# A change to a kernel

A Trainium2 kernel in Tile. Each change is traced through the code before it is run; then its result is given, and at the end why.

## The inputs

From the reference program:

~~~python
D_MODEL = 1024
BATCH = 1
SEQ = 1024
DEPTH = 2
CTX_LEN = 256
GRID_W = 64
N_MIXERS = 3
MIXER_POOL = 0
MIXER_ATTN = 1
MIXER_RET = 2
POOL_WINDOWS = (2, 4, 8, 16)
POOL_GROUP = D_MODEL // 4
ATTN_HEADS = 8
ATTN_KV_HEADS = 2
ATTN_HEAD_DIM = D_MODEL // ATTN_HEADS
ATTN_GROUP = ATTN_HEADS // ATTN_KV_HEADS
Q_BLOCK = 128
ROPE_THETA = 10000.0
RET_HEADS = 4
RET_DK = D_MODEL // RET_HEADS
RET_DV = 2 * D_MODEL // RET_HEADS
RET_CHUNK = 128
D_FF = 2816
CONV_WIDTH = 3
EPS = 1e-6
kernel_name = 'hybrid_pool_gqa_retention_convffn_dit'
_drawn_inputs = setup_inputs
def setup_inputs(seed: int = 0) -> dict:
    key = jax.random.key(seed)
    ks = jax.random.split(key, 22)
    n_pool, n_attn, n_ret = _layer_counts()
    d = D_MODEL
    def nrm(k, shape):
        return jax.random.normal(k, shape, jnp.float32)
    def w(k, shape, fan_in, gain=1.0):
        return nrm(k, shape) * (gain * fan_in ** -0.5)
    def ones_noise(k, shape):
        return 1.0 + 0.05 * nrm(k, shape)
    decay_base = jnp.asarray(np.log(2.0 ** (5 + np.arange(RET_HEADS)) - 1.0).astype(np.float32))
    return {
        'x': nrm(ks[0], (BATCH, SEQ, d)),
        'c': nrm(ks[1], (BATCH, d)),
        'ctx': nrm(ks[2], (BATCH, CTX_LEN, d)),
        'c_ctx': nrm(ks[3], (d,)),
        'ada_w': w(ks[4], (DEPTH, d, 6 * d), d, 0.5),
        'ada_b': 0.01 * nrm(ks[5], (DEPTH, 6 * d)),
        'norm_w': ones_noise(ks[6], (DEPTH, 2, d)),
        'pool_w': w(ks[7], (n_pool, 4, POOL_GROUP, POOL_GROUP), POOL_GROUP),
        'pool_b': 0.01 * nrm(ks[8], (n_pool, d)),
        'pool_scale': ones_noise(ks[9], (n_pool, d)),
        'attn_w_qkv': w(ks[10], (n_attn, d, (ATTN_HEADS + 2 * ATTN_KV_HEADS) * ATTN_HEAD_DIM), d),
        'attn_q_gain': ones_noise(ks[11], (n_attn, ATTN_HEAD_DIM)),
        'attn_k_gain': ones_noise(ks[12], (n_attn, ATTN_HEAD_DIM)),
        'attn_w_o': w(ks[13], (n_attn, ATTN_HEADS * ATTN_HEAD_DIM, d), ATTN_HEADS * ATTN_HEAD_DIM),
        'ret_w_in': w(ks[14], (n_ret, d, 2 * RET_HEADS * RET_DK + 2 * RET_HEADS * RET_DV), d),
        'ret_decay_logit': decay_base[None, None, :] + 0.1 * nrm(ks[15], (n_ret, 2, RET_HEADS)),
        'ret_gn_w': ones_noise(ks[16], (n_ret, RET_HEADS * RET_DV)),
        'ret_w_out': w(ks[17], (n_ret, RET_HEADS * RET_DV, d), RET_HEADS * RET_DV),
        'ffn_w_up': w(ks[18], (DEPTH, d, 2 * D_FF), d),
        'ffn_conv_w': w(ks[19], (DEPTH, CONV_WIDTH, 2 * D_FF), CONV_WIDTH),
        'ffn_conv_b': 0.01 * nrm(ks[20], (DEPTH, 2 * D_FF)),
        'ffn_w_down': w(ks[21], (DEPTH, D_FF, d), D_FF),
    }
def setup_inputs(seed=0):
    import zlib
    import numpy as np
    out = dict(_drawn_inputs(seed))
    spreads = {}
    factors = {'ctx': 8.0,
     'c_ctx': 3.441,
     'ada_b': 3.839,
     'pool_b': 8.0,
     'pool_scale': 3.914,
     'attn_q_gain': 8.0,
     'attn_k_gain': 8.0,
     'ffn_conv_b': 8.0}
    for name, (base, spread) in spreads.items():
        noise = np.random.default_rng([zlib.crc32(name.encode()), seed]).standard_normal(out[name].shape)
        drawn = base * np.exp(spread * noise) if base else spread * noise
        out[name] = __import__('jax').numpy.asarray(drawn.astype(out[name].dtype))
    for name, factor in factors.items():
        out[name] = (out[name] * factor).astype(out[name].dtype)
    return out
~~~

## The kernel

This version passes the check below. Parts that the changes do not touch are left out, as marked.

~~~python
from contextlib import ExitStack
import numpy as np
import concourse.bass as bass
import concourse.tile as tile
from concourse import mybir
from concourse.masks import make_identity
from concourse._compat import with_exitstack
F32 = mybir.dt.float32
F32R = mybir.dt.float32r
AF = mybir.ActivationFunctionType
ALU = mybir.AluOpType
AX = mybir.AxisListType
# ... lines 13 to 22 left out
DFF = 2816
NJ = DFF // P
# ... lines 25 to 47 left out
def _band_table():
# ... lines 49 to 51 left out
    for g, w in enumerate(WINDOWS):
# ... lines 53 to 64 left out
def backbone(ctx: ExitStack, tc: tile.TileContext, io, out: bass.AP):
    nc = tc.nc
    x_in = io["x"].rearrange("b s d -> (b s) d")
    ctx_in = io["ctx"].rearrange("b s d -> (b s) d")
    ada_w = io["ada_w"]
    dram = ctx.enter_context(tc.tile_pool(name="dram", bufs=1, space=DRAM))
    x1_d = dram.tile([TOK, D], F32, name="x1_d")
    x2_d = dram.tile([LAT, D], F32, name="x2_d")
    g0_d = [dram.tile([P, TOK], F32, name=f"g0_d{j}") for j in range(NJ)]
    sg0_d = [dram.tile([2, P, LAT], F32, name=f"sg0_d{f}") for f in range(NJ // 2)]
    tw0_d = [dram.tile([2, P, D], F32, name=f"tw0_d{f}") for f in range(NJ // 2)]
# ... lines 76 to 78 left out
    cp = ctx.enter_context(tc.tile_pool(name="const", bufs=1))
    pp = ctx.enter_context(tc.tile_pool(name="psum", bufs=1, space=PSUM))
# ... lines 81 to 84 left out
    conv = [cp.tile([P, 4, 2 * NJ], F32, name=f"conv{l}") for l in range(2)]
# ... lines 86 to 95 left out
    def at(kb, *shape, r=False):
        n, o = int(np.prod(shape)), int(round(kb * 1024))
        key = o, n, r
        if key not in placed:
            placed[key] = nc.alloc_sbuf_tensor_at(
                f"a{o}_{n}{'r' if r else ''}", [P, n], F32R if r else F32, offset=arena0 + o).ap()
        v = placed[key]
        if len(shape) == 2:
            v = v.rearrange("p (a b) -> p a b", b=shape[1])
        elif len(shape) == 3:
            v = v.rearrange("p (a b c) -> p a b c", b=shape[1], c=shape[2])
        return v
# ... lines 108 to 146 left out
    def on(t, *fns):
        for fn in fns:
# ... lines 149 to 285 left out
    def make_bands():
        o = 0
        for v in (1, 2):
            eng = nc.vector if v == 1 else nc.gpsimd
            eng.tensor_copy(bands[v], bands[0])
            for g, w in enumerate(WINDOWS):
# ... lines 292 to 300 left out
    def window(kt, o, n):
# ... lines 302 to 313 left out
        for q, (i, a, b, sh) in enumerate(parts):
# ... lines 315 to 330 left out
        row_parts(x, at(141, 256, r=True), at(142, 256), gate_t)
# ... lines 332 to 353 left out
    def shift_a():
        nc.gpsimd.memset(zs, 0.0)
        for s in range(2):
            sh = mod[:, 0, 0, s]
            for g, w in enumerate(WINDOWS):
# ... lines 359 to 370 left out
        row_parts(x, at(129, 256, r=True), at(130, 256), bias_t)
# ... lines 372 to 414 left out
    for q, u in enumerate(units0[:5]):
# ... lines 416 to 433 left out
    for n, i in enumerate((0, 1, 8, 9, 2, 3, 4, 5, 6, 7)):
# ... lines 435 to 440 left out
    for n, i in enumerate((8, 9, 0, 1)):
# ... lines 442 to 455 left out
        acts = sorted(acts, key=lambda a: a[0])
# ... lines 457 to 467 left out
    NH2, HC = NJ // 2, 512
    def tt2(o, x, y, op):
        return lambda: nc.vector.tensor_tensor(out=o, in0=x, in1=y, op=op)
    def sums_load(src, dst):
        nc.sync.dma_start(dst.rearrange("p a b -> p (a b)"), src)
    def kept(dst, wa, wb):
        return [lambda q=q, w=w: nc.sync.dma_start(dst[q], w.rearrange("p a b -> p (a b)")) for q, w in enumerate((wa, wb))]
# ... lines 475 to 487 left out
    last = NJ - 1
# ... lines 489 to 493 left out
    t_sp = [(at(o, HK, 512, r=True), lo) for o, lo in
            zip((136, 104, 144, 96), (flo0[0][:, :HK], flo0[512][:, HK:], flo0[512][:, :HK], flo0[0][:, HK:]))]
# ... lines 496 to 499 left out
    sum0 = at(112, 2, HC), at(116, 2, HC)
    PLAIN = ("a11", "a12", "a21", "a22")
    OPS = ("a11", "s2", "a12", "s1", "s3", "s4", "a21", "a22")
    place = {(j, op): slots[((0, 1, 8, 9), (2, 3, 4, 5))[j][n]] for j in range(2) for n, op in enumerate(PLAIN)}
    place.update({(j, op): slots[(8 * (j - 2) + n) % 10] for j in range(2, NJ) for n, op in enumerate(OPS)})
# ... lines 505 to 556 left out
    def conv_ops(l, j, half, dst, src, n):
        cv, f = conv[l], half * NJ + j
# ... lines 559 to 567 left out
    def timed(t, gaps, fns):
        return [(t + g, fn) for g, fn in zip(gaps, fns)]
# ... lines 570 to 633 left out
        nc.scalar.activation(hi, pt[:, 0:n], AF.Identity, scale=sc, bias=sh)
        eng = nc.vector if kt % 2 else nc.gpsimd
        eng.tensor_tensor(out=lo, in0=f, in1=hi.bitcast(F32), op=ALU.subtract)
    def ada_last(k):
        ada_mm(5 * KT + k)
        if k == KT - 1:
            ada_row(at(144, 256))
    def t0_subs(q):
        b11, b21 = feat0[0][:, q], feat0[0][:, HK + q]
        b12, b22 = feat0[512][:, q], feat0[512][:, HK + q]
        for o, x, y in ((b11, b12, b11), (b12, b22, b12), (b22, b22, b11), (b21, b21, b22)):
            nc.vector.tensor_tensor(out=o, in0=x, in1=y, op=ALU.subtract)
    def t0_hi(m):
        nc.scalar.copy(t_sp[m][0], t_f32[m])
    def t0_lo(m):
        nc.vector.tensor_tensor(out=t_sp[m][1], in0=t_f32[m], in1=t_sp[m][0].bitcast(F32), op=ALU.subtract)
    t3 = Ring(bank(b) for b in (1, 3, 5))
    turns = [(0.22, lambda kt=kt: turn_h2(co, kt, t3())) for kt in range(KT)]
    turns += [(0.44, lambda kt=kt, o=o: turn_h2(o, kt, t3())) for o in (0, 512) for kt in range(KT)]
    ada5 = [(0.5, lambda k=k: ada_last(k)) for k in range(KT)]
    ada5_rows = [(0.2, lambda: ada_turn(5, bank(7)[:, 256:512])), (0.1, lambda: to_row(mod[:, 0, 5], 2, 0, bank(7), at(145, P)))]
    pe, end, use = turns[:3], {}, {}
    rest = turns[3:]
    def put(items, j=None, p=None, every=0, also=()):
        also = list(also)
        t0 = span(pe)
        for n, item in enumerate(items):
            pe.append(item)
            if every and rest and n % every == every - 1:
                pe.append(rest.pop(0))
            if also:
                pe.append(also.pop(0))
        t1 = span(pe) + 0.05
        if p is not None:
            end[j, p] = t1
            if j:
                op = STEP[p]
                use[j, op] = min(t0, use.get((j, op), (t0,))[0]), t1
    for p in ("Ga", "Va", "Gb", "Vb"):
        put(step0(0, p), 0, p, every=2)
    put(plain0(0, 0, 0), every=1, also=ada5)
    t_raw = span(pe) + 2
    nothing = (0, lambda: None)
    put(plain0(0, 1, 0), every=2, also=[nothing] * 3 + ada5_rows[:1] + [nothing] * 2 + ada5_rows[1:])
    t_man = span(pe)
    put(plain0(1, 0, 0), every=2)
    assert not rest
    t_lat = span(pe)
    put(plain0(1, 1, 0))
    for half in range(2):
        put(plain0(0, half, 512))
    end0 = span(pe) + 0.05
    for half in range(2):
        put(plain0(1, half, 512))
    end1 = span(pe) + 0.05
    for p in ("Ga", "Va", "Gb", "Vb"):
        put(step0(1, p), 1, p)
    order = [(j, p) for j in range(2, last) for p in (1, 6, 2, "Ga", "Gb", 5, 7, 3, "Va", 4, "Vb")]
    order += [(last, p) for p in (1, 6, 2, "Ga", "Gb", 5, 7, "Va", "Vb", 3, 4)]
    for j, p in order:
        put(step0(j, p), j, p)
    acts = [(1, lambda: rstd_of(4, NLT))] + [(2, lambda i=i: norm2(i, i > 5)) for i in range(4, NLT)]
    acts += [(t_man, lambda: ctx.enter_context(tc.manual_schedule()))]
    acts += [(t_lat + 0.01 * q, lambda q=q: t0_subs(q)) for q in range(HK)]
    acts += [(t_lat + 2 + n, lambda m=m: t0_hi(m)) for n, m in enumerate((1, 0, 2, 3))]
    acts += [(t_lat + 6 + n, lambda m=m: t0_lo(m)) for n, m in enumerate((1, 0, 2, 3))]
    for j, t in ((0, end0), (1, end1)):
        acts += ctx_acts(j, end[j, "Gb"], end[j, "Vb"]) + lat_acts(j, t - 0.7 + 1.3 * j, t - 0.7, t + 4 + 6 * j, 3.8 + 4.5 * j)
    acts += [(t_raw + 0.1 * n, lambda op=op: w0_make(1, op)) for n, op in enumerate(PLAIN)]
    t_made = 0
    for j in range(2, NJ):
        if j < last:
            acts.append((max(t_made, use[j, "a11"][0] - 9) + 0.01, lambda j=j: w0_load(j + 1)))
        for n, op in enumerate(OPS):
            old = [e for e in use if place[e] is place[j, op] and e[0] < j]
            t = max([use[e][1] for e in old] + [use[j, op][0] - 9, t_made + 0.02, end0 + (5 if n > 1 else 0) if j == 2 else 0])
            t_made = t
            acts.append((t, lambda j=j, op=op: w0_make(j, op)))
        made_at = {**(made_at if j > 2 else {}), j: t_made}
    for j in range(2, NJ):
# ... lines 714 to 723 stand in the diff
    PRODUCTS = (1, 6, 2, 7, 5, 4, 3)
    BX, BY = (0, 1, 6, 7), (2, 3, 4, 5)
    BANKS0 = {p: BY if p in (1, 2, 5, 3) else BX for p in PRODUCTS}
    seq0 = [("ctx", f) for f in range(NJ)] + [(p, f) for p in PRODUCTS for f in range(NH2)]
    def units_at(g_d, sg_d, first):
        h = [slice(o, o + HC) for o in (first, HC - first)]
        k = [slice(HC * (q ^ (first > 0)), HC * (q ^ (first > 0)) + HC) for q in range(2)]
        return {1: lambda f: g_d[f][:, h[0]], 2: lambda f: g_d[f + NH2][:, h[0]], 4: lambda f: g_d[f + NH2][:, h[1]],
                6: lambda f: sg_d[f][0][:, k[0]], 7: lambda f: sg_d[f][0][:, k[1]],
                3: lambda f: sg_d[f][1][:, k[0]], 5: lambda f: sg_d[f][1][:, k[1]]}
    def weights_at(w_dn, tw_d):
        a, b = slice(0, HC), slice(HC, D)
        return {1: lambda f: w_dn[f][:, a], 2: lambda f: w_dn[f + NH2][:, a], 3: lambda f: w_dn[f + NH2][:, b],
                5: lambda f: tw_d[f][0][:, a], 7: lambda f: tw_d[f][0][:, b],
                4: lambda f: tw_d[f][1][:, a], 6: lambda f: tw_d[f][1][:, b]}
    G0_AT, W0_AT = units_at(g0_d, sg0_d, HC), weights_at(w_dn0, tw0_d)
    wdc = Ring((at(a, D, r=True), at(b, D, r=True)) for a, b in ((152, 156), (80, 84), (88, 92), (120, 124)))
    gdc_raw = Ring(at(108 + q, CTX) for q in range(4))
    gdc = Ring(hl(136 + 2 * q, CTX) for q in range(4))
    wgd0 = Ring((hl(a, HC), hl(b, HC)) for a, b in ((64, 68), (112, 116), (88, 92), (120, 124), (80, 84)))
    x0_in, t0_out = Ring(at(o, HC) for o in (76, 78, 128, 130)), Ring(at(o, HC) for o in (142, 144))
    g2rows = [at(72, D), at(56, D)]
    d0_raw, d0 = {}, {}
    def d0_load(n, parts=(0, 1)):
        if n < len(seq0):
            p, f = seq0[n]
            ctx_ = p == "ctx"
            if 0 in parts:
                r = raw()
                d0_raw[n] = [r, None] if ctx_ else [r[:, 0:HC], r[:, HC:D]]
                nc.sync.dma_start(d0_raw[n][0], w_dn0[f] if ctx_ else W0_AT[p](f))
            if 1 in parts:
                if ctx_:
                    d0_raw[n][1] = gdc_raw()
                nc.sync.dma_start(d0_raw[n][1], g0_d[f][:, LAT:TOK] if ctx_ else G0_AT[p](f))
    def d0_split(n):
        if n < len(seq0):
            w, u = d0_raw.pop(n)
            ws, gs = (wdc(), gdc()) if seq0[n][0] == "ctx" else wgd0()
            split(*gs, u, nc.vector)
            split(*ws, w)
            d0[n] = ws, gs
    def d0_next(n):
        d0_split(n)
        d0_load(n + 4)
    def d0_item(n, a):
        p, f = seq0[n]
        def mm():
            (wh, wl), (gh, gl) = d0[n]
            if p == "ctx":
                t, c = a // 2 * P, a % 2 * HC
                mm3(bank(BX[a]), gh[:, t : t + P], gl[:, t : t + P], wh[:, c : c + HC], wl[:, c : c + HC], f == 0, f == last, True)
            else:
                mm3(bank(BANKS0[p][a]), gh[:, a * P : (a + 1) * P], gl[:, a * P : (a + 1) * P], wh, wl,
                    p in (1, 6, 5) and f == 0, f == NH2 - 1, True)
        return (T3, mm)
    xin0 = {}
    def x0_get(i, half):
        xin0[i, half] = x0_in()
        nc.sync.dma_start(xin0[i, half], x1_d[i * P : (i + 1) * P, half * HC : (half + 1) * HC])
    def cut0(i, half):
        return tm(i, half * HC, (half + 1) * HC), g2rows[int(i >= NLT)][:, half * HC : (half + 1) * HC]
    def d0_out(i, half, b, add=False):
        v, g2 = cut0(i, half)
        if add:
            nc.vector.tensor_tensor(out=v, in0=bank(b), in1=v, op=ALU.add)
        nc.vector.tensor_tensor(out=v, in0=v if add else bank(b), in1=g2, op=ALU.mult)
        nc.vector.tensor_tensor(out=v, in0=v, in1=xin0[i, half], op=ALU.add)
    def u20_out(i):
        v, g2 = cut0(i, 1)
        nc.vector.tensor_tensor(out=v, in0=v, in1=g2, op=ALU.mult)
        nc.vector.tensor_tensor(out=v, in0=v, in1=xin0[i, 1], op=ALU.add)
    def last0_out(a):
        v, g2 = cut0(4 + a, 1)
        o = t0_out()
        nc.vector.tensor_tensor(out=o, in0=bank(BANKS0[3][a]), in1=g2, op=ALU.mult)
        nc.vector.tensor_tensor(out=v, in0=v, in1=o, op=ALU.add)
    rows = {2: 2, 5: 3}
    accs = [at(32 + 4 * s, D) for s in range(4)] + [at(92, D)]
    arow = [[at(o + 4 * q, D) for q in range(2)] for o in (48, 84)]
# ... lines 804 to 810 left out
    def ada_load(n):
        u, k = ada_list[n]
        nc.sync.dma_start(ada_row1(n), ada_w[1, k * P : (k + 1) * P, u * D : (u + 1) * D])
    def ada_op(n):
        u, k = ada_list[n]
        streams = 2 if u < 2 else 1
        def op(s):
# ... lines 818 to 826 left out
            if s == streams - 1 and n + 2 not in (ADA0, ADA0 + 1, len(ada_list), len(ada_list) + 1):
                ada_load(n + 2)
        return [lambda s=s: op(s) for s in range(streams)]
    def ada_reduce(u):
# ... lines 831 to 834 left out
        def add_up():
            ps = small()[:, 0:256]
            for s, acc in enumerate(av):
# ... lines 838 to 910 left out
    def prep_items(i, banks, on_act=False):
        return [(0.45, lambda hf=hf: prep_b(i, hf, banks(), on_act)) for hf in range(2)]
    mmb = Ring(bank(b) for b in (2, 3, 4, 0, 1))
    def project(i, cg, bank_=None):
        hh, hlo = h1s[i % 2]
        wh, wl = wq[cg]
        qk = qks[i % 2]
        ps = []
        def mm(k):
            if not k:
                ps.append(mmb() if bank_ is None else bank_)
            mm3(ps[0], hh[:, k], hlo[:, k], wh[:, k], wl[:, k], k == 0, k == KT - 1)
        def evac():
            if cg < 2:
                nc.scalar.copy(qk[:, 4 * cg : 4 * cg + 4].rearrange("p h d -> p (h d)"), ps[0])
            else:
                nc.scalar.copy(qk[:, HEADS:NH].rearrange("p h d -> p (h d)"), ps[0][:, 0:256])
                nc.scalar.copy(vlat[:, i] if i < NLT else vc[:, i - NLT], ps[0][:, 256:512])
        return [(T3, lambda k=k: mm(k)) for k in range(KT)] + [(0, evac)]
    def shape_qk(i, which, part):
        lat = i < NLT
        h0, h1 = (0, HEADS) if which == "q" else (HEADS, NH)
        nh = h1 - h0
        qk = qks[i % 2]
        qv, tmp = qk[:, h0:h1], (qtmp7 if i == NLT - 1 and which == "q" else qtmp)[:, h0:h1]
        h_ = hs[:, :, 2 * (i % 2) + (which == "q"), 0:nh]
        if part == 0:
            nc.scalar.activation(tmp, qv, AF.Square)
            nc.vector.tensor_reduce(out=h_[:, 0], in_=tmp, axis=AX.X, op=ALU.add)
            rstd_a(h_[:, 0], HD, h_[:, 2])
            return
        if part == 1:
            rstd_b(h_[:, 0], HD, *(h_[:, q] for q in range(1, 4)))
            (nc.gpsimd if i == NLT - 1 and which == "q" else nc.vector).tensor_tensor(out=qv, in0=qv, in1=h_[:, 2, :, None].broadcast_to([P, nh, HD]), op=ALU.mult)
        eng = nc.gpsimd if which == "q" else nc.vector
        if part == 1:
            eng.tensor_tensor(out=qv, in0=qv, in1=gain[:, int(which == "k"), None].broadcast_to([P, nh, HD]),
                              op=ALU.mult)
            return
        for op in rope_ops(i, which) if lat else ():
            op()
    def rope_ops(i, which):
        late = i == NLT - 1 and which == "q"
        dve = nc.gpsimd if i >= NLT - 2 and which == "q" else nc.vector
        h0, h1 = (0, HEADS) if which == "q" else (HEADS, NH)
        nh = h1 - h0
        qk = qks[i % 2]
        tmp = (qtmp7 if late else qtmp)[:, h0:h1]
        eng = nc.gpsimd if which == "q" else nc.vector
        q4 = qk.rearrange("p h (a u d) -> p h a u d", a=2, u=2)[:, h0:h1]
        x1b, x2b = q4[:, :, :, 0], q4[:, :, :, 1]
        cosv, sinv = (css[i % 2][:, e, None].broadcast_to([P, nh, 64]).rearrange("p h (a d) -> p h a d", a=2)
                      for e in range(2))
        tv = tmp.rearrange("p h d -> p (h d)").rearrange("p (e h a d) -> p e h a d", e=2, a=2, d=32)
        def sines():
            eng.tensor_tensor(out=tv[:, 0], in0=x1b, in1=sinv, op=ALU.mult)
            dve.tensor_tensor(out=tv[:, 1], in0=x2b, in1=sinv, op=ALU.mult)
        def step(x, y, op):
            return lambda: dve.tensor_tensor(out=x, in0=x, in1=y, op=op)
        return [sines, step(x2b, cosv, ALU.mult), step(x1b, cosv, ALU.mult),
                step(x1b, tv[:, 1], ALU.subtract), step(x2b, tv[:, 0], ALU.add)]
    def turn_q(i, banks, halves=(0, 1)):
        for hf in halves:
            pt = banks()
            for q in range(4):
                nc.tensor.transpose(pt[:, q * P : (q + 1) * P], qks[i % 2][:, 4 * hf + q], ident)
            nc.scalar.copy(tm(i, hf * 512, (hf + 1) * 512), pt)
    def turn_k(i, pt=None):
        pt = tp() if pt is None else pt
        for q in range(KVH):
            nc.tensor.transpose(pt[:, q * P : (q + 1) * P], qks[i % 2][:, HEADS + q], ident)
        kv_ = pt[:, 0 : KVH * P].rearrange("p (h t) -> p h t", h=KVH)
        split(kth[:, :, i * P : (i + 1) * P], ktl[:, :, i * P : (i + 1) * P], kv_, nc.vector)
    nc.vector.tensor_scalar(out=gain[:, 0], in0=gain[:, 0], scalar1=HD ** -0.5, scalar2=None, op0=ALU.mult)
    def shape_acts(i, which, *times):
        return [(t, lambda p=p: shape_qk(i, which, p)) for p, t in enumerate(times[: 3 if i < NLT else 2])]
    base = span(pe)
    acts += [(made_at[last - 1 + n // 2] + 0.01 + 0.01 * n, lambda n=n: d0_load(n, (0,))) for n in range(4)]
    acts += [(end[last, 6 + n // 2] + 0.01 * n, lambda n=n: d0_load(n, (1,))) for n in range(4)]
    t = max(end[last, 7] + 0.1, made_at[last] + 0.1)
# ... lines 991 to 997 stand in the diff
    TAIL, ahead_, ndone = 4, 2, {}
    tail_n = len(seq0) - TAIL
    for n, (p, f) in enumerate(seq0[:tail_n]):
        t = span(pe)
        acts.append((t + 2.7 * (n == 1), lambda k=n + ahead_: d0_next(k)))
        if n in (NJ - 1, tail_n - 3):
            acts.append((t + 1.3, lambda k=n + ahead_ + 1: d0_next(k)))
            ahead_ += 1
        if n == tail_n - 2:
            pe += prep_items(8, t01)
        if n == 1:
            pe += [d0_item(q, a) for a2 in range(2) for q in range(2) for a in (2 * a2, 2 * a2 + 1)]
        elif n:
            pe += [d0_item(n, a) for a in range(4)]
        if f == (last if p == "ctx" else NH2 - 1):
            ndone[p] = span(pe)
    pe += prep_items(9, t01)
    tail = span(pe)
    between = [project(8, 2, bank(6)) + prep_items(0, t01), project(9, 2, bank(7)), [], []]
    for a in range(4):
        pe += [d0_item(n, a) for n in range(tail_n, len(seq0))]
        acts.append((span(pe) + 0.05, lambda a=a: last0_out(a)))
        pe += between[a]
    for q in range(4):
        i, half = 8 + q // 2, q % 2
        acts += [(ndone["ctx"] - 8, lambda i=i, half=half: x0_get(i, half)),
                 (ndone["ctx"] + 0.05 + 2.6 * q, lambda i=i, half=half, b=BX[q]: d0_out(i, half, b))]
    for a in range(4):
        lo, hi, d = a, 4 + a, 2.6 * a + 0.05
        acts += [
            (ndone[1] + 0.05, lambda a=a, lo=lo: nc.scalar.copy(tm(lo, 0, HC), bank(BANKS0[1][a]))),
            (ndone[6] + d, lambda a=a, lo=lo, hi=hi: plus(tm(hi, HC, D), bank(BANKS0[6][a]), tm(lo, 0, HC))),
            (ndone[2] - 8, lambda hi=hi: x0_get(hi, 0)),
            (ndone[2] + d, lambda a=a, hi=hi: d0_out(hi, 0, BANKS0[2][a])),
            (ndone[7] + d, lambda a=a, lo=lo: plus(tm(lo, HC, D), bank(BANKS0[7][a]), tm(lo, 0, HC))),
            (ndone[2] + 14, lambda hi=hi: x0_get(hi, 1)),
            (ndone[2] + 18.5 + d / 2, lambda hi=hi: u20_out(hi)),
            (ndone[5] - 8, lambda lo=lo: x0_get(lo, 1)),
            (ndone[5] + d, lambda a=a, lo=lo: d0_out(lo, 1, BANKS0[5][a], True)),
            (ndone[4] - 8, lambda lo=lo: x0_get(lo, 0)),
# ... lines 1038 to 1046 stand in the diff
    acts += [(ndone[4] + 2, lambda: setattr(small, "items", [bank(0), bank(1)]))]
    for u, t in enumerate((ndone[2] + 11, ndone[2] + 13, ndone[4] + 9)):
        acts += [(t + 4.5 * n, fn) for n, fn in enumerate(ada_reduce(u))]
    acts += [(ndone[5] + 2 + 0.1 * q, lambda q=q: wq_load(2, q)) for q in range(4)]
    acts += [(ndone[5] + 14.5 + 8 * q, lambda q=q: wq_split(2, q)) for q in range(4)]
    acts += [(tail - 13, lambda: prep_a(8)), (tail - 10, lambda: prep_s(8)), (tail - 5, lambda: prep_a(9)), (tail - 3, lambda: prep_s(9)),
             (tail + 1, lambda: prep_a(0)), (tail + 4, lambda: prep_s(0)), (tail + 13, lambda: prep_a(1)), (tail + 17, lambda: prep_s(1))]
    acts += [(tail + 0.1 * q, lambda q=q: wq_load(0, q)) for q in range(4)]
    acts += [(tail + 4.5 + 3.6 * q, lambda q=q: (wq_split(0, q), wq_load(1, q))) for q in range(4)]
    base = span(pe)
    acts += [(base + 0.5 + 1.5 * q, lambda q=q: wq_split(1, q, nc.vector if q % 2 else None)) for q in range(4)]
    acts += shape_acts(8, "k", tail + 9.5, tail + 12, 0) + [(base - 3, lambda: rope_in(0))]
    acts += shape_acts(9, "k", base + 0.3, base + 2, 0)
    for i in range(NLT - 1):
        body = project(i, 2)
        if i > 1:
            body += [(0.9, lambda i=i: turn_q(i - 2, tp))]
        if i == 0:
            body.insert(5, (0.2, lambda: turn_k(8)))
        if i == 1:
            body.insert(5, (0.2, lambda: turn_k(0)))
        body += prep_items(i + 1, tp) + project(i, 0)
        if i == 0:
            body += [(0.2, lambda: turn_k(9))]
        body += project(i, 1)
        acts += [(base + 16, lambda i=i: rope_in(i + 1))]
        acts += shape_acts(i, "k", base + (7.5 if i else 5.45), base + 9.5, base + 10)
        if i + 2 < NLT:
            acts += [(base + 7.2, lambda i=i: prep_a(i + 2)), (base + 10.5, lambda i=i: prep_s(i + 2))]
        end = base + span(body)
        acts += shape_acts(i, "q", *(end + 0.1, end + 1.5, end + (13 if i < NLT - 2 else 14)))
        if i:
            body += [(0.2, lambda i=i: turn_k(i))]
        pe += body
        base += span(body)
    NHG = HEADS // KVH
    NU = NLT * KVH
    vh, vl = hl(0, NT, KVH * HD)
    probs = [at(o, TOK) for o in (20, 25, 148, 104, 153, 96, 137, 142, TM + 32)]
    qsp = [(at(30, NHG, P, r=True), at(109, NHG, P, r=True)), (at(TM + 37, NHG, P, r=True), at(101, NHG, P, r=True))]
    qsp1 = hl(32, NHG, P)
    pts = Ring(hl(o, 512) for o in (160, 164, 168, 172))
    ptb = Ring(bank(b) for b in (5, 6))
    woh, wol = hl(32, KT, D)
    woraw = Ring([at(132, D)])
    def q_split(u):
        i, kv = divmod(u, KVH)
        qh, ql = qsp1 if u == 1 else qsp[u % 2]
        split(qh, ql, tm(i, kv * 512, (kv + 1) * 512).rearrange("p (h t) -> p h t", h=NHG))
    def score(u, h):
        i, kv = divmod(u, KVH)
        qh, ql = qsp1 if u == 1 else qsp[u % 2]
        par = h % 2
        parts = ((0, 512), (512, 512), (1024, 256)) if par == 0 else ((256, 512), (768, 512), (0, 256))
        for o, n in parts:
            mm3(psum[:, par * TOK + o : par * TOK + o + n], qh[:, h], ql[:, h],
                kth[:, kv, o : o + n], ktl[:, kv, o : o + n], True, True)
    def soft_max(u, h):
        par = h % 2
        pb, s_ = probs[(4 * u + h) % len(probs)], stt[:, 4 * (u % 2) + h]
        nc.vector.tensor_scalar(out=pb, in0=psum[:, par * TOK : (par + 1) * TOK], scalar1=-1.0, scalar2=None,
                                op0=ALU.mult, op1=ALU.min, accum_out=s_[:, 0:1])
    def soft_exp(u, h):
        pb, s_ = probs[(4 * u + h) % len(probs)], stt[:, 4 * (u % 2) + h]
        nc.scalar.activation(pb, pb, AF.Exp, scale=-1.0, bias=s_[:, 0:1], accum_out=s_[:, 1:2])
    def soft_div(u, h):
        pb, s_ = probs[(4 * u + h) % len(probs)], stt[:, 4 * (u % 2) + h]
        nc.vector.reciprocal(s_[:, 2:3], s_[:, 1:2])
        nc.gpsimd.tensor_scalar(out=pb, in0=pb, scalar1=s_[:, 2:3], scalar2=1.0, op0=ALU.mult, op1=ALU.mult)
    turned = {}
    def turn_p(n):
        u, k = divmod(n, NT)
        pt = ptb()
        for h in range(NHG):
            nc.tensor.transpose(pt[:, h * P : (h + 1) * P], probs[(4 * u + h) % len(probs)][:, k * P : (k + 1) * P], ident)
        turned[n] = pts()
        split(*turned[n], pt, nc.vector)
    def pv(n):
        u, k = divmod(n, NT)
        i, kv = divmod(u, KVH)
# ... lines 1127 to 1144 left out
    for n, e in enumerate(ahead):
# ... lines 1146 to 1150 left out
    acts += shape_acts(i7, "k", base + 5.3, base + 6.5, base + 7)
    acts += [(base + 6, lambda: q_split(0)), (base + 11.5, lambda: q_split(1)), (base + 16.7, lambda: shape_qk(i7, "q", 0))]
    acts += [(base + 18.5, lambda: v_split(8)), (base + 25, lambda: v_split(0, nc.vector)), (base + 27.5, lambda: v_split(2, nc.vector))]
# ... lines 1154 to 1169 left out
    for q in range(2):
        ada_load(ADA0 + q)
    def ada_add(n):
        nc.gpsimd.tensor_tensor(out=accs[4], in0=accs[4], in1=ada_row1(n), op=ALU.add)
        if n + 2 < len(ada_list):
            ada_load(n + 2)
    extra = {}
    slots = [n for n in range(NT, NTOT) if n % NT in (4, 8)]
    for n, t in zip(range(ADA0, len(ada_list)), slots):
        u, k = ada_list[n]
        extra.setdefault(t, []).append(ada_ops[u][k])
# ... lines 1181 to 1183 left out
        for m, fn in enumerate(sums):
# ... lines 1185 to 1190 left out
    side.update(zip((4, 6, 7, 9, 11, 13), [lambda: shape_qk(i7, "q", 1)] + rope_ops(i7, "q")))
# ... lines 1192 to 1247 left out
    g_d = [dram.tile([P, LAT], F32, name=f"g_d{j}") for j in range(NJ)]
    sg_d = [dram.tile([2, P, LAT], F32, name=f"sg_d{f}") for f in range(NJ // 2)]
    tw_d = [dram.tile([2, P, D], F32, name=f"tw_d{f}") for f in range(NJ // 2)]
# ... lines 1251 to 1316 left out
    def up_acts(j, end):
# ... lines 1318 to 1320 left out
        def ident(half):
            f = half * NJ + j
            src = psum[:, b[1] * 512 : (b[1] + 2) * 512] if half == 0 else psum[:, 4 * 512 : 6 * 512]
            nc.scalar.activation(cs1[half], src, AF.Identity, scale=cv[:, 1, f : f + 1], bias=cv[:, 3, f : f + 1])
        def tap(half, t):
            f = half * NJ + j
# ... lines 1327 to 1341 left out
        if not j:
            fns, t = [fn for _, fn in conv_of(0, 0, 0)], end[0, "value"]
            times = end[0, "gate"] + 0.05, t - 4.5, t - 3.5, t + 0.3, t + 0.05, end[1, 6] + 0.02, end[1, 6] + 0.03, end[1, 6] + 0.3, end[1, 6] + 1.6
            return list(zip(times, fns))
# ... lines 1346 to 1394 left out
    order += [(j, p) for j in range(3, NJ) for p in (1, 6, 2, 5, 7, 3, 4)]
# ... lines 1396 to 1409 left out
    acts = [(2, lambda: w_split(1, 1)), (4, lambda: t_op(0, 0, nc.vector)), (8, lambda: w_split(1, 2))]
    acts += [(8.1 + 0.1 * m, lambda m=m: t_op(m, 0, nc.vector)) for m in (1, 2, 3)]
    acts += [(9 + 0.1 * m, lambda m=m: t_op(m, 1, nc.vector)) for m in range(4)]
    acts += [(14 + 0.1 * n, lambda m=m, q=q: t_hi(m, q)) for n, (m, q) in enumerate(((1, 0), (0, 0), (1, 1), (0, 1)))]
    acts += [(18.5, lambda: t_lo(1, nc.vector)), (18.6, lambda: t_lo(0, nc.vector))]
    acts += [(18.7, lambda: w_split(1, 3)), (18.8, lambda: w_split(1, 0)), (18.9, lambda: w_load(2)), (20, lambda: w_split(1, 4)), (20.1, lambda: w_split(2, 5))]
    acts += [(19 + 0.1 * n, lambda m=m, q=q: t_hi(m, q)) for n, (m, q) in enumerate(((2, 0), (2, 1), (3, 0), (3, 1)))]
    acts += [(end[1, 6] + 0.1, lambda: t_lo(2, nc.vector)), (end[1, 6] + 0.2, lambda: t_lo(3, nc.vector))]
    for j in range(NJ):
        acts += up_acts(j, end)
    for j in range(2, NJ):
        t = end[j - 2, 4]
        acts += [(t + 0.1, lambda j=j: w_load(j + 1))] if j + 1 < NJ else []
        if j < 4:
            for q in range(4):
                acts.append((t + (5.05 + 0.6 * (q - 2) if j == 2 and q > 1 else 0.3 + 0.01 * q), lambda j=j, q=q: w_sums(j)[q]()))
            for q, which in enumerate((5, 1, 0, 2, 3, 4)):
# ... lines 1427 to 1437 left out
    sum_a, sum_b = at(184, 2, HC), at(204, 2, HC)
    G_AT, W_AT = units_at(g_d, sg_d, 0), weights_at(w_dn, tw_d)
    base = span(pe)
    sums1 = side_sums(w_dn, g_d, tw_d, sg_d, False)
    for j in range(3, NJ):
        rows_, make = sums1[j - 3]
        fns, stores = make(sum_a, sum_b)
        t = end[j, 6] + 0.02
        acts += [(end[j - 1, 7] + 0.1 + 0.01 * q, lambda r=r, w=w: sums_load(r, w)) for q, (r, w) in enumerate(zip(rows_, (sum_a, sum_b)))]
        acts += [(t + 0.01 * m, fn) for m, fn in enumerate(fns)] + [(t + 3 + 0.1 * q, fn) for q, fn in enumerate(stores)]
    for n, m in enumerate((2, 0, 1)):
        rows_, make = sums1[NJ - 3 + m]
        wab = [at(o, 2, HC) for o in ((64, 68), (72, 76), (80, 84))[n]]
        t = (base - 4.5, base - 4.4, base + 10)[n]
        acts += [(t + 0.01 * q, lambda r=r, w=w: sums_load(r, w)) for q, (r, w) in enumerate(zip(rows_, wab))]
        fns, stores = make(*wab)
        t = base + (8.2, 13.8, 20.2)[n]
        acts += [(t + 1.36 * q, fn) for q, fn in enumerate(fns)] + [(t + 5.5 + 0.1 * q, fn) for q, fn in enumerate(stores)]
    BANKS = {p: BX if p in (1, 2, 5, 3) else BY for p in PRODUCTS}
    seq = [(p, f) for p in PRODUCTS for f in range(NH2)]
    wd_raw, g_raw = (Ring(at(o + 2 * q, HC) for q in range(4)) for o in (168, 208))
    wd_sp = Ring(hl(o, HC) for o in (16, 96, 104, 48, 52, 32))
    g_sp = Ring(hl(o, HC) for o in (20, 100, 136, 196, 56, 60, 36))
    p1_s, u2_s, u3_s = at(0, 4, HC), at(8, 4, HC), at(112, 4, HC)
    x_in3, stage = Ring(at(64 + 2 * q, HC) for q in range(8)), Ring(at(80 + 2 * q, HC) for q in range(8))
# ... lines 1463 to 1483 left out
    def x_get(i, half):
        xin[i, half] = x_in3()
        nc.sync.dma_start(xin[i, half], x2_d[i * P : (i + 1) * P, half * HC : (half + 1) * HC])
    def dn_store(i, half, o):
        nc.sync.dma_start(out[0, i * P : (i + 1) * P, half * HC : (half + 1) * HC], o)
    def dn_out(a, half, row, other=None):
        i = 4 * row + a
        ps, o, g2 = bank(BANKS[{(0, 0): 2, (1, 1): 5, (1, 0): 4}[row, half]][a]), stage(), g2r[:, half * HC : (half + 1) * HC]
# ... lines 1492 to 1498 left out
    def u2_out(a):
        u2 = u2_s[:, a]
        nc.vector.tensor_tensor(out=u2, in0=u2, in1=g2r[:, HC:D], op=ALU.mult)
        nc.vector.tensor_tensor(out=u2, in0=u2, in1=xin[a, 1], op=ALU.add)
    def last_out(a):
        o = stage()
        nc.vector.tensor_tensor(out=o, in0=bank(BANKS[3][a]), in1=g2r[:, HC:D], op=ALU.mult)
        nc.vector.tensor_tensor(out=o, in0=o, in1=u2_s[:, a], op=ALU.add)
        dn_store(a, 1, o)
    early = end[NJ - 2, 4]
# ... lines 1509 to 1511 left out
    acts += [(base - 1, lambda: dn_split(2)), (base - 0.9, lambda: dn_load(6)), (base - 3, lambda: row_in(g2r, 3))]
    AHEAD, TAIL = 3, 4
    done = {}
    for n, (p, f) in enumerate(seq):
# ... lines 1516 to 1546 left out
_INS = ["x", "c", "ctx", "c_ctx", "ada_w", "ada_b", "norm_w", "pool_w", "pool_b", "pool_scale",
# ... lines 1548 to 1565 left out
~~~

## The check

Each version is built for the chip and then run in the instruction-level simulator with its race detector on. The run must end, and the outputs must be finite and agree with the reference within bounds. A version can fail by a data race, a semaphore race, a deadlock, NaN or inf, wrong values, a read of memory that it has not written, or a refusal by the build. The simulator fills memory that was never written with NaN and refuses most reads of bytes that still belong to an earlier tile. Tile gives a tile its slot at its first write; tiles of one tag take their slots in the order in which the code first writes them, while other ready work may be reordered; a deadlock over slots is found when the kernel is built.

## Change 1, to the kernel above

~~~diff
--- before.py
+++ after.py
@@ -714,10 +714,10 @@
         acts += up0_acts(j, end)
     w_dn0 = io["ffn_w_down"][0].rearrange("(f p) c -> f p c", p=P)
     sums0 = side_sums(w_dn0, g0_d, tw0_d, sg0_d, True)
-    def sums0_acts(n, t_load, t_make, gap, t_keep):
+    def sums0_acts(n, t_load, t_make, gap, t_keep, wab=sum0):
         rows_, make = sums0[n]
-        fns, stores = make(*sum0)
-        r = [(t_load + 0.01 * q, lambda r=r, w=w: sums_load(r, w)) for q, (r, w) in enumerate(zip(rows_, sum0))]
+        fns, stores = make(*wab)
+        r = [(t_load + 0.01 * q, lambda r=r, w=w: sums_load(r, w)) for q, (r, w) in enumerate(zip(rows_, wab))]
         return r + [(t_make + gap * m, fn) for m, fn in enumerate(fns)] + [(t_keep + 0.1 * q, fn) for q, fn in enumerate(stores)]
     for j in range(3, NJ):
         acts += sums0_acts(j - 3, end[j - 1, 7] + 0.1, end[j, 6] + 0.15, 0.01, end[j, 6] + 7)
@@ -991,7 +991,7 @@
     acts += [(t + 1.5 * n, lambda n=n: d0_next(n)) for n in range(2)]
     raw.n = 0
     acts += [(base + 0.3, lambda: row_in(g2rows[1], 1)), (base + 0.2, lambda: row_in(g2rows[0], 0))]
-    acts += [(base + 8 + q, lambda q=q: ada_load(q)) for q in range(2)]
+    acts += [(base + 3 + q, lambda q=q: ada_load(q)) for q in range(2)]
     ada_ops = {u: [op for n, e in enumerate(ada_list) if e[0] == u for op in ada_op(n)] for u in range(6)}
     t01 = Ring((bank(0), bank(1)))
     tp = Ring(bank(b) for b in (6, 7, 5))
@@ -1038,9 +1038,9 @@
             (ndone[4] + 0.05 + 1.9 * a, lambda a=a, lo=lo: d0_out(lo, 0, BANKS0[4][a], True)),
         ]
     for n in range(3):
-        t = base + 2 + 15 * n
-        acts += sums0_acts(NJ - 3 + n, t, t + 5, 1.3, t + 11)
-    acts += [(base + 8 + 4.4 * n, op) for n, op in enumerate(op for u in range(2) for op in ada_ops[u])]
+        t = ndone["ctx"] - 1 + 8.7 * n
+        acts += sums0_acts(NJ - 3 + n, t, t + 5, 0.9, t + 9, [at(o, 2, HC) for o in ((96, 100), (144, 104))[n % 2]])
+    acts += [(base + 10 + 4.3 * n, op) for n, op in enumerate(op for u in range(2) for op in ada_ops[u])]
     acts += [(ndone[7] + 3 + 5.5 * n, op) for n, op in enumerate(ada_ops[2])]
     small.n = 0
     acts += [(ndone[2] + 10.5, lambda: setattr(small, "items", [bank(2), bank(3)]))]
~~~

### Trace

1. Hunks, in order.
 - `sums0_acts` gains `wab=sum0`. `make` and the loads take `wab` instead of `sum0` (`at(112, 2, HC)`, `at(116, 2, HC)`).
 - The first two `ada_load` calls move from `base + 8 + q` to `base + 3 + q`. They write `ada_row1(0)` and `ada_row1(1)`.
 - The last three sums (entries 19, 20, 21) move from `base + 2 + 15 * n` to `ndone["ctx"] - 1 + 8.7 * n`. The step gap becomes 0.9, the stores move to `t + 9`, and the buffers become (96, 100), (144, 104), (96, 100).
 - The ops of `ada_ops[0]` and `ada_ops[1]` move from `base + 8 + 4.4 * n` to `base + 10 + 4.3 * n`.

2. Default argument. `sum0 = at(112, 2, HC), at(116, 2, HC)` stands before the `def`, so the default binds to the same pair. The loop `for j in range(3, NJ)` passes no `wab` and issues the same 19 entries (j-3 = 0..18) as before. `wab` is evaluated once per call, and `r=r, w=w` fixes each load's operands, so no late binding leads the three new calls to the wrong pair.

3. Shapes. `at(o, 2, HC)` is 1024 fp32, or 4 KiB per partition, the shape `sum0` has. The four places are 96..99, 100..103, 144..147 and 104..107 KiB; no two overlap. The operands remain plain F32 in SBUF.

4. Order inside one call. Do all compute steps precede the stores? The body of `make` is left out, so the count comes from its other callers. Layer 1 issues steps at 1.36 with stores 5.5 after the first, which orders at most five (4 * 1.36 = 5.44). Old layer 0 allowed five (4 * 1.3 = 5.2 against 6). Now the fifth is at t + 5 + 3.6 = t + 8.6, before t + 9. If there are five steps or fewer, all precede the stores. Loads at t and t + 0.01 precede t + 5.

5. Reuse of (96, 100). With N = ndone["ctx"]: n=0 loads at N-1, computes N+4..N+7.6, stores N+8 and N+8.1. n=1 uses (144, 104): loads N+7.7, stores N+16.7. n=2 loads (96, 100) at N+16.4, after n=0's stores are issued at N+8.1. The overwrite comes later in program order, so it is a tracked write after read. n=1 and n=2 overlap in time but not in bytes.

6. Do the products read the sums before they are stored? Entries 19..21 make the last side sums; with j-3 tied to completed steps, those look like the sums of f = 8..10, though the list itself is left out. The first product that reads a sum is 6 (`sg_d[f][0]`, `tw_d[f][1]`), after 11 units of product 1. In `seq0`, product 6 with f=0 has index 33, f=8 index 41, f=10 index 43. `d0_next(k)` loads k+4; after n=21 `ahead_` is 3, so unit n loads n+7. Index 41 is loaded in unit 34, twelve units after N. A unit is four `T3` items, about 2.6 by the spacing of the `2.6 * a` evacuations, so near N+31. Even index 33 (unit 26, about N+10) concerns f=0, made long before.

7. Continue to the last entry: stores at N-1+17.4+9 = N+25.4 and N+25.5. Index 43 is loaded near N+36. All stores stand before their readers in program order. The DRAM destinations are tiles of the `dram` pool, so the read waits for the store's completion. Were entry 21 needed for f=8 instead, N+31 still lies after N+25.5. This closes with margin.

8. Who else holds 96..107 and 144..147 between N-1 and N+26? Printed users:
 - `wdc`: 152..159, 80..95, 120..127.
 - `gdc_raw`: 108..111. `gdc`: 136..143.
 - `wgd0`: 64..71, 112..119, 88..95, 120..127, 80..87.
 - `x0_in`: 76..79 and 128..131. `g2rows`: 72..75 and 56..59.
 - `accs`: 32..47 and 92..95. `arow`: 48..55 and 84..91.
 None meets the new ranges.

9. `t0_out` is `at(142)`, `at(144)`, 2 KiB each, so 144..145 overlaps the new buffer. It is taken only by `last0_out`, in the tail, far beyond N+16.7. The `t_sp` places (136, 104, 144, 96) are split halves whose consumers (`step0` in products 5, 6, 7 and 4) end at `base`, well before N-1.

10. The old place was 112..119. `wgd0` gives its second slot (112, 116) to index 23, split by `d0_next` just before N, so the old buffers could not have served at N-1; the new pairs avoid that collision. Removing the reads there leaves `wgd0` only fewer users.

11. `raw()` and `ada_row1` have their places in lines left out. Whether they touch 96..107 or 144..147 cannot be read from the printed lines.

12. `ada_load` at base+3 and base+4: the first op is now at base+10, so the load precedes its read. Later loads come from `ada_load(n + 2)` in the last stream of op n, after that row's read, an order not changed. Whether `ada_row1`'s bytes are still read by last layer 0 up operations between base+3 and base+8 is undecidable here.

13. End of the ada ops: 2 * 8 * 2 = 32 ops, the last at base + 10 + 31 * 4.3 = base+143.3, formerly base+144.4. `ada_reduce(0)` starts at `ndone[2] + 11`, about base + 57 + 3 * 28.6 + 11 = base+154. Accumulation still precedes reduction.

14. Weighing. The riskiest new access is the load into (96, 100) at N-1, with the reuse at N+16.4. Issue order of its own stores closes the reuse, and the printed rings avoid the range. The stores at N+25.5 precede the first dependent product loads. What remains is the hidden placement of `raw` and `ada_row1`. No printed line shows a fault, so the forecast is a pass.

Verdict before the run: it passes the check (chance of passing: 77 in 100).

### Result

The version passed the check.

## Why change 1 passed

A near version read memory that it had not written, or went out of bounds:

~~~text
RuntimeError: Attempt to read data for sbuf tensor a114688_1024_191 (id: 78) accessed memory that's potentially conflicting with
  - a116736_512r_1182 (line 100, id: 169)
~~~

From that version to this one:

~~~diff
--- before.py
+++ after.py
@@ -715,8 +715,8 @@
     w_dn0 = io["ffn_w_down"][0].rearrange("(f p) c -> f p c", p=P)
     sums0 = side_sums(w_dn0, g0_d, tw0_d, sg0_d, True)
-    def sums0_acts(n, t_load, t_make, gap, t_keep):
+    def sums0_acts(n, t_load, t_make, gap, t_keep, wab=sum0):
         rows_, make = sums0[n]
-        fns, stores = make(*sum0)
-        r = [(t_load + 0.01 * q, lambda r=r, w=w: sums_load(r, w)) for q, (r, w) in enumerate(zip(rows_, sum0))]
+        fns, stores = make(*wab)
+        r = [(t_load + 0.01 * q, lambda r=r, w=w: sums_load(r, w)) for q, (r, w) in enumerate(zip(rows_, wab))]
         return r + [(t_make + gap * m, fn) for m, fn in enumerate(fns)] + [(t_keep + 0.1 * q, fn) for q, fn in enumerate(stores)]
     for j in range(3, NJ):
@@ -1039,6 +1039,6 @@
         ]
     for n in range(3):
-        t = base + 2 + 22 * n
-        acts += sums0_acts(NJ - 3 + n, t, t + 10, 1.3, t + 16)
+        t = ndone["ctx"] - 1 + 8.7 * n
+        acts += sums0_acts(NJ - 3 + n, t, t + 5, 0.9, t + 9, [at(o, 2, HC) for o in ((96, 100), (144, 104))[n % 2]])
     acts += [(base + 10 + 4.3 * n, op) for n, op in enumerate(op for u in range(2) for op in ada_ops[u])]
     acts += [(ndone[7] + 3 + 5.5 * n, op) for n, op in enumerate(ada_ops[2])]
~~~

The weak place is the scratch pair of the last three side sums. The near version kept `make(*sum0)`, so all three used `at(112, 2, HC)` and `at(116, 2, HC)`. It issued the third entry's loads from `base + 46`, its steps from `base + 56` and its stores from `base + 62`.

The ring `wgd0` has `(112, 116)` as its second slot. Index 23 of `seq0` takes it when `d0_next(23)` is issued at the start of unit 21. With about 2.6 per unit, that is near `base + 54.6`: after the loads, before the steps. `split` then writes 114 KiB, which is `a116736_512r`. The later read of `a114688_1024`, the 112 KiB buffer, is refused. Entry and index are likely, since the message names only the two tensors.

The passing version gives these sums `(96, 100)`, `(144, 104)`, `(96, 100)`. No printed ring live in that window holds these bytes. Entry 21 reloads the first pair at `ndone["ctx"] + 16.4`, after entry 19's stores are issued at +8 and +8.1.

The deciding rule comes from the message and the code: separate `at` placements may overlap, and data must be consumed before another placement overwrites it.

On a chip. No chip run of this version is shown, and a pass in the simulator leaves that open.

The trace in hindsight. The forecast was right. Step 10 decided it: the old buffers meet the second `wgd0` slot, taken by index 23 just before the context product ends, and the near run's message supports that. Step 8 gives the other half, since 96 to 107 and 144 to 147 KiB meet no printed ring then. The recount holds: index 41 loads in unit 34, the last stores fall at +25.4 and +25.5, and the last ada op falls at `base + 143.3` against a reduction near `base + 154`. Step 4 inferred at most five compute steps, step 6 guessed the order of the sums and the unit length, and steps 11 and 12 left `raw` and `ada_row1` open. The pass settles those doubts for the checker only.

To carry over. When scratch work at hand-placed addresses moves later in an issue schedule, find the ring rotation at which another placement of the same bytes is first written, and check that the last read of the scratch is issued before it. If the buffers move instead, check the new bytes against every ring live in that window, and the stores against their first reader.
